# A change to a kernel

A Trainium2 kernel in raw Bass. Each change is traced through the code before it is run; then its result is given, and at the end why.

## The inputs

From the reference program:

~~~python
D_MODEL = 1024
BATCH = 1
SEQ = 2048
DEPTH = 2
DEC_BATCH = 1
DEC_SEQ = 32
PAST_LEN = 512
CHUNK = 64
EPS = 1e-6
H_A = 4
DK_A = 64
DV_A = 128
GATE_RANK_A = 16
GATE_NORM_A = 16.0
W_A = H_A * DV_A
H_B = 8
KVH_B = 2
G_B = H_B // KVH_B
HD_B = 64
W_B = H_B * HD_B
WINDOW = 128
WINDOW_CHUNKS = WINDOW // CHUNK
N_BUCKETS = 32
MAX_DISTANCE = 128
D_INNER_C = 2 * D_MODEL
P_C = 64
H_C = D_INNER_C // P_C
G_C = 4
HPG_C = H_C // G_C
N_C = 128
CONV_W = 4
CONV_DIM = D_INNER_C + 2 * G_C * N_C
N_AB = (DEPTH + 1) // 2
N_CL = DEPTH // 2
SPLIT_AB = (H_A * DK_A, H_A * DK_A, W_A, GATE_RANK_A, W_A, W_B, KVH_B * HD_B, KVH_B * HD_B, W_B)
D_IN_AB = 2 * H_A * DK_A + 2 * W_A + GATE_RANK_A + 2 * W_B + 2 * KVH_B * HD_B
SPLIT_C = (D_INNER_C, CONV_DIM, H_C)
D_IN_C = D_INNER_C + CONV_DIM + H_C
kernel_name = 'hybrid_gla_swa_ssd_stream_step'
F32 = jnp.float32
_drawn_inputs = setup_inputs
def setup_inputs(seed: int = 0) -> dict:
    key = jax.random.key(seed)
    ks = jax.random.split(key, 32)
    def nrm(i, shape, scale):
        return jax.random.normal(ks[i], shape, F32) * scale
    win_rows = min(WINDOW, PAST_LEN)
    dt0 = jnp.exp(jax.random.uniform(ks[20], (N_CL, H_C), F32) * (math.log(0.1) - math.log(0.001)) + math.log(0.001))
    dt_bias = dt0 + jnp.log(-jnp.expm1(-dt0))
    return {
        'x_prompt': nrm(0, (BATCH, SEQ, D_MODEL), 1.0),
        'x_sample': nrm(1, (DEC_BATCH, DEC_SEQ, D_MODEL), 1.0),
        'cache_swa_k': nrm(2, (N_AB, DEC_BATCH, win_rows, KVH_B, HD_B), 1.0),
        'cache_swa_v': nrm(3, (N_AB, DEC_BATCH, win_rows, KVH_B, HD_B), 1.0),
        'state_gla': nrm(4, (N_AB, DEC_BATCH, H_A, DK_A, DV_A), 0.5),
        'state_ssd': nrm(5, (N_CL, DEC_BATCH, H_C, P_C, N_C), 0.5),
        'state_conv': nrm(6, (N_CL, DEC_BATCH, CONV_W - 1, CONV_DIM), 1.0),
        'rms_g': 1.0 + nrm(7, (DEPTH, D_MODEL), 0.02),
        'w_in_ab': nrm(8, (N_AB, D_MODEL, D_IN_AB), D_MODEL ** -0.5),
        'w_gate_up_a': nrm(9, (N_AB, GATE_RANK_A, H_A * DK_A), GATE_RANK_A ** -0.5),
        'b_gate_a': nrm(10, (N_AB, H_A * DK_A), 0.1),
        'g_out_a': 1.0 + nrm(11, (N_AB, DV_A), 0.02),
        'g_q_b': 1.0 + nrm(12, (N_AB, HD_B), 0.02),
        'g_k_b': 1.0 + nrm(13, (N_AB, HD_B), 0.02),
        'sink_b': nrm(14, (N_AB, H_B), 0.5),
        'rel_bias': nrm(15, (N_BUCKETS, H_B), 0.5),
        'w_out_ab': nrm(16, (N_AB, W_A + W_B, D_MODEL), (W_A + W_B) ** -0.5),
        'w_in_c': nrm(17, (N_CL, D_MODEL, D_IN_C), D_MODEL ** -0.5),
        'conv_w_c': nrm(18, (N_CL, CONV_W, CONV_DIM), CONV_W ** -0.5),
        'conv_b_c': nrm(19, (N_CL, CONV_DIM), 0.02),
        'dt_bias_c': dt_bias,
        'a_log_c': jnp.log(jax.random.uniform(ks[21], (N_CL, H_C), F32, 1.0, 16.0)),
        'd_skip_c': 1.0 + nrm(22, (N_CL, H_C), 0.1),
        'g_y_c': 1.0 + nrm(23, (N_CL, D_INNER_C), 0.02),
        'w_out_c': nrm(24, (N_CL, D_INNER_C, D_MODEL), D_INNER_C ** -0.5),
    }
def setup_inputs(seed=0):
    import zlib
    import numpy as np
    out = dict(_drawn_inputs(seed))
    spreads = {}
    factors = {'g_out_a': 4.422, 'g_q_b': 8.0, 'g_k_b': 2.836, 'sink_b': 8.0, 'g_y_c': 4.055}
    for name, (base, spread) in spreads.items():
        noise = np.random.default_rng([zlib.crc32(name.encode()), seed]).standard_normal(out[name].shape)
        drawn = base * np.exp(spread * noise) if base else spread * noise
        out[name] = jnp.asarray(drawn.astype(out[name].dtype))
    for name, factor in factors.items():
        out[name] = (out[name] * factor).astype(out[name].dtype)
    return out
~~~

## The kernel

This version passes the check below. Parts that the changes do not touch are left out, as marked.

~~~python
from contextlib import ExitStack
import numpy as np
import concourse.bass as bass
from concourse import mybir
ALU = mybir.AluOpType
ACT = mybir.ActivationFunctionType
AX = mybir.AxisListType
F32 = mybir.dt.float32
U32 = mybir.dt.uint32
F32R = mybir.dt.float32r
P = 128
DM = 1024
KT = DM // P
# ... lines 14 to 16 left out
HA, DK, DV, RANK = 4, 64, 128, 16
# ... lines 18 to 25 left out
QA, KA, VA = 0, HA * DK, 2 * HA * DK
GL = VA + HA * DV
ZA = GL + RANK
QB = ZA + HA * DV
# ... lines 30 to 39 left out
A_V1, A_KV = VA + 256, QB
A_VG = 256 + RANK
A_W = QB + 2 * P
# ... lines 43 to 70 left out
def bc(ap, n):
    a, b = ap.shape
    return ap.unsqueeze(2).to_broadcast([a, b, n])
# ... lines 74 to 90 left out
def program(nc, a, o):
    ctx = ExitStack()
    with ctx:
        psum = [ctx.enter_context(nc.psum_tensor(f"bank{i}", [P, 512], F32)) for i in range(8)]
# ... lines 95 to 98 left out
        c["causal"] = sb("causal", [P, P])
# ... lines 100 to 110 left out
        d["skew"] = nc.dram_tensor("skew", [P, HB, REL], F32).ap()
# ... lines 112 to 129 left out
        with ExitStack() as ab:
            w = {"region": region}
            w["raw_b"], w["wout_low"] = two_views(nc, ab, "wb_raw", "wout_low_ab", [P, KT, DM])
            with ExitStack() as gla:
                w["wup"] = sb("wup", [RANK, HA * DK], gla)
                w["xin"] = sb("xin", [P, DM], gla)
                w["raw_a"], w["wa_low"] = two_views(nc, gla, "wa_raw", "wa_low", [P, KT, A_W])
# ... lines 137 to 142 left out
def setup(nc, a, c, d, w, psum):
    with ExitStack() as ctx:
# ... lines 145 to 158 left out
        def weights(eng, k):
            raw = w["raw_a"][:, k, :]
            eng.dma_start(raw[:, 0:QB], wv[k][:, 0:QB]).then_inc(c["wa_in"][k], 16)
            eng.dma_start(raw[:, QB:A_W], wv[k][:, KB:ZB]).then_inc(c["wa_in"][k], 16)
        r128 = "(r p) -> r p"
        params = (
# ... lines 165 to 182 left out
            (c["causal"][:, :], a["c_causal"]),
# ... lines 184 to 193 left out
        def _(dve):
# ... lines 195 to 199 left out
            for k, (dst, n) in enumerate(((c["vec"], V_ROWS), (c["convw"], TAPS * CT), (c["convs"], 3 * CT))):
# ... lines 201 to 207 left out
            nc.vector.tensor_scalar(c["acol"][:, :], c["acol"][:, :], -1.0, None, ALU.mult)
            dve.wait_ge(s["cols_copied"], 1)
            nc.vector.tensor_scalar(c["vec"][:, V_GQ:V_GQ + 1], c["vec"][:, V_GQ:V_GQ + 1], HD ** -0.5, None, ALU.mult)
        @block.scalar
        def _(act):
            for dst, src in params[1::2]:
                act.dma_start(dst, src).then_inc(s["params_in"], 16)
            act.dma_start(w["wup"][:, :], a["w_gate_up_a"][0]).then_inc(c["wa_in"][0], 16)
            for k in range(1, KT, 2):
                weights(act, k)
            act.wait_ge(s["params_in"], 16 * n_in)
            nc.scalar.activation(c["acol"][:, :], alog[:, :], ACT.Exp).then_inc(s["exp_a"], 1)
            act.wait_ge(s["offsets_copied"], HB)
            act.dma_start(d["skew"], frep).then_inc(c["skew_out"], 16)
        @block.tensor
        def _(pe):
            pe.wait_ge(s["params_in"], 16 * n_in)
            pe.wait_ge(s["table_spread"], 1)
            for h in range(HB):
                nc.tensor.matmul(psum[h][:, 0:REL], trep[:, h, :], onehot[:, :], start=True, stop=True).then_inc(s["offsets_full"], 1)
            for k, (src, n) in enumerate(((rows, V_ROWS), (wrows, TAPS * CT), (srows, 3 * CT))):
                pe.wait_ge(s["offsets_copied"], k + 1)
                nc.tensor.transpose(psum[k][:, 0:n], src[:, :], c["ident"][0:n, 0:n]).then_inc(s["cols_full"], 1)
    return s
class Tile:
    def __init__(self, t, odd=0):
        self.t, self.fixed = t, isinstance(t, int)
        self.buf = (t if self.fixed else odd) % 2
        self.sample = self.fixed and t == 0
        self.R = DEC if self.sample else P
        self.nth2 = t + 2 - self.buf
def tiles(start, step, end, eng):
    start(Tile(0), Tile(1))
    step(Tile(0), Tile(1), Tile(2))
    step(Tile(1), Tile(2), Tile(3))
    with eng.Fori(2, NT - 3, 2) as t:
        for i in range(2):
            step(Tile(t + i, i), Tile(t + i + 1, 1 + i), Tile(t + i + 2, i))
    step(Tile(NT - 3), Tile(NT - 2), Tile(NT - 1))
    step(Tile(NT - 2), Tile(NT - 1), None)
    end(Tile(NT - 1))
def since(eng, sem, x, back, n=1):
    if not x.fixed or x.t >= back:
        eng.wait_ge(sem, n * (x.t - back + 1))
def layer_gla(nc, a, o, c, d, w, psum):
    with ExitStack() as ctx:
        def sb(name, shape, dtype=F32):
            return ctx.enter_context(nc.sbuf_tensor(name, shape, dtype))
        wup, xin, raw_a, wl = w["wup"], w["xin"], w["raw_a"], w["wa_low"]
        spare, n_a = w["region"][0], KT * A_W
        wh = w["region"][1][:, 0:n_a].rearrange("p (k n) -> p k n", k=KT)
        xn = spare[:, n_a:n_a + DM]
        hh = [sb(f"hT_high{i}", [P, KT, P], F32R) for i in range(2)]
        hl = [sb(f"hT_low{i}", [P, KT, P], F32R) for i in range(2)]
        qk = spare[:, n_a + DM:n_a + DM + 512]
        vg = [sb(f"v_tok{i}", [P, 512 + A_VG]) for i in range(2)]
        glow = sb("glow", [RANK, P])
        lsp = spare[:, n_a + DM + 512:n_a + DM + 768].rearrange("p (j r) -> p j r", j=2)
        bcum = sb("bcum", [P, 2, P])
        bsc = sb("bsc", [P, 4, 2])
        ebl = sb("ebl", [P, 2, 2])
        eq = sb("eq", [P, 2, P])
        ek = sb("ek", [P, 2, P])
        ekd = sb("ekd", [P, 2, P])
        qz = sb("qz", [P, HA, P])
        kd = sb("kd", [P, 2, P])
        attm = sb("attm", [P, HA, P])
        za = [sb(f"za{i}", [P, HA * DV]) for i in range(2)]
        sq = sb("o_squares", [P, DV])
        oh, ol = sb("oa_high", [P, 4, P], F32R), sb("oa_low", [P, 4, P], F32R)
        st = sb("st", [P, 64])
        S = [sb("S_sample", [P, 2, DV]), sb("S_prompt", [P, 2, DV])]
        Sc = sb("S_scaled", [P, 2, DV])
        s = names(nc, "gla", """w_high w_low s0_in hT_out0 hT_out1 kv_out0 kv_out1 oa_out s_out
            act_x act_g act_o dve_x dve_g dve_o init0
            ssq_x var_x rs_x rstd_x xn_made h_full h_high h_low
            qk_full qk_copied vg_full v0_full vg_copied v0_copied glt_full glow_copied qkt_full
            gup_full g_abs g_ln b_scal eb_made q_made s_scaled kd_full kd_copied att_full att_copied
            za_full za_tanh za_made o_full o_sq o_var o_ln oa_made sup_full s_new oat_full oat_high oat_low""")
        block = ctx.enter_context(nc.Block())
# ... lines 288 to 295 stand in the diff
            wv = a["w_in_ab"][0].rearrange("(k p) n -> k p n", p=P)
            def next_weights():
                sp.wait_ge(c["skew_out"], 16)
                for k in range(KT):
                    raw = w["raw_b"][:, k, :]
                    sp.dma_start(raw[:, 0:512], wv[k][:, QB:KB]).then_inc(c["wb_in"][k], 16)
                    sp.dma_start(raw[:, 512:DM], wv[k][:, ZB:D_AB]).then_inc(c["wb_in"][k], 16)
            def load_x(x):
                sp.wait_ge(s["xn_made"], x.t)
                sp.dma_start(xin[0:x.R, :], xp[x.t - 1]).then_inc(c["x_in"], 16)
            def store_h(x):
                sp.wait_ge(s["h_low"], 2 * x.t + 2)
                for dst, src in ((d["hh"], hh), (d["hl"], hl)):
                    sp.dma_start(dst[x.t].rearrange("p (k r) -> p k r", k=KT)[:, :, 0:x.R],
                                 src[x.buf][:, :, 0:x.R].bitcast(F32)).then_inc(hT_out[x.buf], 16)
            def store_kv(x):
                sp.wait_ge(s["v0_copied"], x.t + 1)
                sp.dma_start(d["kv"][x.t][0:x.R, :], vg[x.buf][0:x.R, 256:512]).then_inc(kv_out[x.buf], 16)
            def store_oa(x):
                sp.wait_ge(s["oat_low"], x.t + 1)
                for dst, src in ((d["oah"], oh), (d["oal"], ol)):
                    sp.dma_start(dst[x.t].rearrange("p (k r) -> p k r", k=4)[:, :, 0:x.R],
                                 src[:, :, 0:x.R].bitcast(F32)).then_inc(s["oa_out"], 16)
            def start(x, n):
                sp.dma_start(S[0][:, :, :], a["state_gla"][0, 0].rearrange("(j h) k v -> (h k) j v", h=2)).then_inc(s["s0_in"], 16)
                load_x(n)
                store_h(x)
                store_kv(x)
                store_h(n)
                next_weights()
            def step(x, n, m):
                if m is not None:
                    load_x(m)
                store_kv(n)
                if m is not None:
                    store_h(m)
                store_oa(x)
            def end(x):
                store_oa(x)
                sp.wait_ge(s["s_new"], NT)
                for k, dst in enumerate((o["gla_sample"], o["gla_prompt"])):
                    sp.dma_start(dst[0, 0].rearrange("(j h) k v -> (h k) j v", h=2), S[k][:, :, :]).then_inc(s["s_out"], 16)
            tiles(start, step, end, sp)
            sp.wait_ge(s["s_out"], 32)
            sp.wait_ge(s["oa_out"], 32 * NT)
            for i in range(2):
                sp.wait_ge(hT_out[i], 32 * ((NT + 1 - i) // 2))
                sp.wait_ge(kv_out[i], 16 * ((NT + 1 - i) // 2))
        @block.gpsimd
        def _(pool):
            nc.gpsimd.memset(qz[:, :, :], 0.0).then_inc(s["init0"], 1)
            nc.gpsimd.memset(attm[:, :, :], 0.0).then_inc(s["init0"], 1)
            nc.gpsimd.memset(S[1][:, :, :], 0.0).then_inc(s["init0"], 1)
        @block.scalar
        def _(act):
            A = nc.scalar.activation
            cx, cg, co = (Chain(act, y) for y in (s["act_x"], s["act_g"], s["act_o"]))
            def weights_high():
                for k in range(KT):
                    act.wait_ge(w_in[k], 32 if k else 48)
                    A(wh[:, k, :], raw_a[:, k, :], ACT.Copy, scale=c["vec"][:, V_RMS0 + k:V_RMS0 + k + 1]).then_inc(s["w_high"], 1)
            def norm_x(x):
                t, R = x.t, x.R
                cx.tile(t)
                act.wait_ge(c["x_in"], 16 * t + 16)
                since(act, s["h_full"], x, 1, 2)
                A(xn[0:R, :], xin[0:R, :], ACT.Square, accum_out=st[0:R, 0:1]).then_inc(s["ssq_x"], 1)
                act.wait_ge(s["var_x"], t + 1)
                cx(A(st[0:R, 2:3], st[0:R, 1:2], ACT.Ln))
                A(st[0:R, 3:4], st[0:R, 2:3], ACT.Exp, scale=-0.5).then_inc(s["rs_x"], 1)
                act.wait_ge(s["rstd_x"], t + 1)
                A(xn[0:R, :], xin[0:R, :], ACT.Copy, scale=st[0:R, 5:6]).then_inc(s["xn_made"], 1)
            def high(x):
                since(act, s["za_full"], x, 2)
                if not x.fixed or x.t >= 2:
                    act.wait_ge(hT_out[x.buf], 16 * (x.nth2 - 2))
                for i in range(2):
                    act.wait_ge(s["h_full"], 2 * x.t + i + 1)
                    A(hh[x.buf][:, 4 * i:4 * i + 4, 0:x.R], B_H[i][:, :].rearrange("p (k r) -> p k r", k=4)[:, :, 0:x.R],
                      ACT.Copy).then_inc(s["h_high"], 1)
# ... lines 376 to 379 left out
            def values(x):
# ... lines 381 to 384 left out
                act.wait_ge(s["v0_full"], x.t + 1)
                if not x.fixed or x.t >= 2:
                    act.wait_ge(kv_out[x.buf], 8 * (x.nth2 - 2))
                A(vg[x.buf][0:R, 0:512], B_V0[0:R, :], ACT.Copy).then_inc(s["v0_copied"], 1)
# ... lines 389 to 401 left out
            def decays(x):
# ... lines 403 to 407 left out
                for j in range(2):
                    A(eq[:, j, 0:R], bcum[:, j, 0:R], ACT.Exp, scale=1 / 16.0, bias=bsc[:, 0, j:j + 1])
                    A(ek[:, j, 0:R], bcum[:, j, 0:R], ACT.Exp, scale=-1 / 16.0, bias=bsc[:, 1, j:j + 1])
# ... lines 411 to 422 left out
            def squares(x):
# ... lines 424 to 426 left out
                for h in range(HA):
                    ins = A(sq[0:R, :], B_O[0:R, h * DV:(h + 1) * DV], ACT.Square, accum_out=st[0:R, 8 + h:9 + h])
                    if h < HA - 1:
# ... lines 430 to 436 left out
            def out_high(x):
                act.wait_ge(s["oat_full"], x.t + 1)
                since(act, s["oa_out"], x, 1, 32)
                A(oh[:, :, 0:x.R], B_OAT[:, :].rearrange("p (k r) -> p k r", k=4)[:, :, 0:x.R], ACT.Copy,
# ... lines 441 to 460 left out
                gate_low(n)
                squares(x)
                gate_logs(n)
                norm_o(x)
                if m is not None:
                    high(m)
                decays(n)
                gate_exp(n)
                out_high(x)
            def end(x):
                keys_turned(x)
                squares(x)
                norm_o(x)
                out_high(x)
            tiles(start, step, end, act)
        @block.vector
        def _(dve):
            V = nc.vector
            cx, cg, co = (Chain(dve, y) for y in (s["dve_x"], s["dve_g"], s["dve_o"]))
            def newton(link, y, v, tmp, out):
                link(V.scalar_tensor_tensor(tmp, y, -0.5, y, ALU.mult, ALU.mult))
                link(V.tensor_tensor(tmp, tmp, v, ALU.mult))
                return V.scalar_tensor_tensor(out, tmp, 1.5, y, ALU.add, ALU.mult)
            def weights_low():
                for k in range(KT):
                    dve.wait_ge(s["w_high"], k + 1)
                    V.scalar_tensor_tensor(wl[:, k, :], raw_a[:, k, :], c["vec"][:, V_RMS0 + k:V_RMS0 + k + 1],
                                           wh[:, k, :].bitcast(F32), ALU.mult, ALU.subtract).then_inc(s["w_low"], 1)
            def norm_x(x):
                t, R = x.t, x.R
                cx.tile(t)
                dve.wait_ge(s["ssq_x"], t + 1)
                V.tensor_scalar(st[0:R, 1:2], st[0:R, 0:1], 1.0 / DM, EPS, ALU.mult, ALU.add).then_inc(s["var_x"], 1)
                dve.wait_ge(s["rs_x"], t + 1)
                newton(cx, st[0:R, 3:4], st[0:R, 1:2], st[0:R, 4:5], st[0:R, 5:6]).then_inc(s["rstd_x"], 1)
            def low(x):
                for i in range(2):
                    dve.wait_ge(s["h_high"], 2 * x.t + i + 1)
                    V.tensor_tensor(hl[x.buf][:, 4 * i:4 * i + 4, 0:x.R],
                                    B_H[i][:, :].rearrange("p (k r) -> p k r", k=4)[:, :, 0:x.R],
                                    hh[x.buf][:, 4 * i:4 * i + 4, 0:x.R].bitcast(F32), ALU.subtract).then_inc(s["h_low"], 1)
            def gate_sums(x):
                t, R = x.t, x.R
                cg.tile(t)
                dve.wait_ge(s["g_abs"], t + 1)
                for j in range(2):
                    cg(V.tensor_scalar(bcum[:, j, 0:R], B_G[:, (j + 1) * P:(j + 1) * P + R],
                                       c["vec"][:, V_BG + j:V_BG + j + 1], 0.0, ALU.add, ALU.min))
                dve.wait_ge(s["g_ln"], t + 1)
                for j in range(2):
                    cg(V.tensor_tensor_scan(bcum[:, j, 0:R], bcum[:, j, 0:R], lsp[:, j, 0:R], 0.0, ALU.add, ALU.subtract))
                mid = R // 2 - 1
                V.tensor_scalar(bsc[:, 0, :], bcum[:, :, mid], -1 / 16.0, None, ALU.mult)
                V.tensor_scalar(bsc[:, 1, :], bcum[:, :, mid], 1 / 16.0, None, ALU.mult)
                V.tensor_scalar(bsc[:, 2, :], bcum[:, :, R - 1], 1 / 16.0, None, ALU.mult).then_inc(s["b_scal"], 1)
            def decayed(x):
                t, R = x.t, x.R
                dve.wait_ge(s["eb_made"], t + 1)
                dve.wait_ge(s["qkt_full"], t + 1)
                since(dve, s["o_full"], x, 1)
                qt = B_QKT[:, :].rearrange("p (j r) -> p j r", j=4)
                q4 = qz[:, :, :].rearrange("p (j e) r -> p j e r", e=2)
                for e, (lo, hi) in enumerate(((0, DK), (DK, P))):
                    V.scalar_tensor_tensor(q4[lo:hi, :, e, 0:R], qt[lo:hi, 0:2, 0:R], DK ** -0.5,
                                           eq[lo:hi, :, 0:R], ALU.mult, ALU.mult)
                V.tensor_tensor(ek[:, :, 0:R], qt[:, 2:4, 0:R], ek[:, :, 0:R], ALU.mult)
                V.tensor_tensor(ekd[:, :, 0:R], qt[:, 2:4, 0:R], ekd[:, :, 0:R], ALU.mult).then_inc(s["q_made"], 1)
                St = S[0] if x.sample else S[1]
                if x.sample:
                    dve.wait_ge(s["s0_in"], 16)
                if not x.fixed or t > 1:
                    dve.wait_ge(s["s_new"], t)
                for j in range(2):
                    ins = V.tensor_scalar(Sc[:, j, :], St[:, j, :], ebl[:, 0, j:j + 1], None, ALU.mult)
                ins.then_inc(s["s_scaled"], 1)
            def gate_made(x):
                dve.wait_ge(s["za_tanh"], x.t + 1)
                zt = za[x.buf][0:x.R, :]
                V.scalar_tensor_tensor(zt, zt, 1.0, B_ZA[0:x.R, :], ALU.add, ALU.mult).then_inc(s["za_made"], 1)
            def masked(x):
# ... lines 541 to 549 stand in the diff
                for j in range(2):
                    for e, (lo, hi) in enumerate(((0, DK), (DK, P))):
                        ins = V.scalar_tensor_tensor(St[lo:hi, j, :], St[lo:hi, j, :], ebl[lo:hi, 1, j:j + 1],
                                                     B_SUP[lo:hi, 2 * P * j + e * DV:2 * P * j + (e + 1) * DV],
                                                     ALU.mult, ALU.add)
                ins.then_inc(s["s_new"], 1)
            def variance_o(x):
                R = x.R
                dve.wait_ge(s["o_sq"], x.t + 1)
                V.tensor_scalar(st[0:R, 12:16], st[0:R, 8:12], 1.0 / DV, EPS, ALU.mult, ALU.add).then_inc(s["o_var"], 1)
            def gated(x):
                R = x.R
                co.tile(x.t)
                dve.wait_ge(s["o_ln"], x.t + 1)
                co(newton(co, st[0:R, 20:24], st[0:R, 12:16], st[0:R, 16:20], st[0:R, 54:58]))
                zt = za[x.buf]
                z3 = zt[0:R, :].rearrange("p (h v) -> p h v", h=HA)
                co(V.tensor_tensor(z3, z3, bc(st[0:R, 54:58], DV), ALU.mult))
                V.tensor_tensor(zt[0:R, :], zt[0:R, :], B_O[0:R, :], ALU.mult).then_inc(s["oa_made"], 1)
            def out_low(x):
                dve.wait_ge(s["oat_high"], x.t + 1)
                V.scalar_tensor_tensor(ol[:, :, 0:x.R], B_OAT[:, :].rearrange("p (k r) -> p k r", k=4)[:, :, 0:x.R],
                                       c["vec"][:, V_GO:V_GO + 1], oh[:, :, 0:x.R].bitcast(F32),
                                       ALU.mult, ALU.subtract).then_inc(s["oat_low"], 1)
            def start(x, n):
                dve.wait_ge(s["init0"], 3)
                norm_x(x)
                low(x)
                weights_low()
                norm_x(n)
                gate_sums(x)
                low(n)
                decayed(x)
                gate_made(x)
            def step(x, n, m):
                dve.wait_ge(s["q_made"], x.t + 1)
                if m is not None:
                    norm_x(m)
                masked(x)
                state(x)
                variance_o(x)
                gate_sums(n)
                gated(x)
                if m is not None:
                    low(m)
                decayed(n)
                gate_made(n)
                out_low(x)
            def end(x):
                masked(x)
                state(x)
                variance_o(x)
                gated(x)
                out_low(x)
            tiles(start, step, end, dve)
        @block.tensor
        def _(pe):
            M, T = nc.tensor.matmul, nc.tensor.transpose
            def project(out, x, col, n, full):
                for k in range(KT):
                    if x.sample:
                        pe.wait_ge(s["w_low"], k + 1)
                    for p, (h, wt) in enumerate(((hh, wh), (hh, wl), (hl, wh))):
                        ins = M(out, h[x.buf][:, k, 0:x.R], wt[:, k, col:col + n],
                                start=(k == 0 and p == 0), stop=(k == KT - 1 and p == 2))
                ins.then_inc(full, 1)
            def turn_x(x):
                pe.wait_ge(s["xn_made"], x.t + 1)
                since(pe, s["vg_copied"], x, 1)
                since(pe, s["v0_copied"], x, 1)
                for k in range(KT):
                    ins = T(B_H[k // 4][:, (k % 4) * P:(k % 4) * P + x.R], xn[0:x.R, k * P:(k + 1) * P], c["ident"][0:x.R, 0:x.R])
                    if k % 4 == 3:
                        ins.then_inc(s["h_full"], 1)
            def queries_keys(x):
                since(pe, s["za_made"], x, 1)
                project(B_QK[0:x.R, :], x, 0, 512, s["qk_full"])
            def attention(x):
# ... lines 628 to 639 stand in the diff
            def values_gate(x):
                pe.wait_ge(s["h_low"], 2 * x.t + 2)
                project(B_VG[0:x.R, 0:A_VG], x, A_V1, A_VG, s["vg_full"])
# ... lines 643 to 651 stand in the diff
                T(B_G[0:RANK, 0:x.R], vg[x.buf][0:x.R, 512 + 256:512 + A_VG], c["ident"][0:x.R, 0:x.R]).then_inc(s["glt_full"], 1)
            def turn_qk(x):
                pe.wait_ge(s["qk_copied"], x.t + 1)
                since(pe, s["q_made"], x, 1)
                for j in range(4):
                    ins = T(B_QKT[:, j * P:j * P + x.R], qk[0:x.R, j * P:(j + 1) * P], c["ident"][0:x.R, 0:x.R])
                ins.then_inc(s["qkt_full"], 1)
            def gate_up(x):
                pe.wait_ge(s["glow_copied"], x.t + 1)
                for j in range(2):
                    ins = M(B_G[:, (j + 1) * P:(j + 1) * P + x.R], wup[:, j * P:(j + 1) * P], glow[:, 0:x.R], start=True, stop=True)
                ins.then_inc(s["gup_full"], 1)
            def outputs(x):
                R = x.R
                pe.wait_ge(s["v0_copied"], x.t + 1)
                pe.wait_ge(s["s_scaled"], x.t + 1)
                pe.wait_ge(s["att_copied"], x.t + 1)
                since(pe, s["oa_made"], x, 1)
                for h in range(HA):
                    out = B_O[0:R, h * DV:(h + 1) * DV]
                    M(out, attm[0:R, h, 0:R], v_of(x, h), start=True, stop=False)
                    ins = M(out, qz[:, h, 0:R], Sc[:, h // 2, :], start=False, stop=True)
                ins.then_inc(s["o_full"], 1)
                pe.wait_ge(s["kd_copied"], x.t + 1)
                for j in range(2):
                    ins = M(B_SUP[:, 2 * P * j:2 * P * (j + 1)], kd[0:R, j, :], vg[x.buf][0:R, 512 * j:512 * j + 256],
                            start=True, stop=True)
                ins.then_inc(s["sup_full"], 1)
            def gate(x):
                pe.wait_ge(s["qk_copied"], x.t + 1)
                project(B_ZA[0:x.R, :], x, ZA, 512, s["za_full"])
            def turn_oa(x):
# ... lines 684 to 689 stand in the diff
            def start(x, n):
                pe.wait_ge(s["init0"], 3)
                turn_x(x)
                values_gate(x)
                queries_keys(x)
                values(x)
                gate_low(x)
                turn_qk(x)
                gate_up(x)
                turn_x(n)
                gate(x)
            def step(x, n, m):
                values_gate(n)
                queries_keys(n)
                attention(x)
                values(n)
                gate_low(n)
                outputs(x)
                turn_qk(n)
                gate_up(n)
                if m is not None:
                    turn_x(m)
                gate(n)
                turn_oa(x)
            def end(x):
                attention(x)
                outputs(x)
                turn_oa(x)
            tiles(start, step, end, pe)
    return s
def layer_swa(nc, a, o, c, d, w, psum):
    with ExitStack() as ctx:
        def sb(name, shape, dtype=F32):
            return ctx.enter_context(nc.sbuf_tensor(name, shape, dtype))
        bias = sb("bias", [P, HB, 2 * P])
        wdt = sb("wdt", [P, KT, HC])
        wh, wl = [w["region"][1][:, i * KT * DM:(i + 1) * KT * DM].rearrange("p (k n) -> p k n", k=KT) for i in range(2)]
        xh, xl, xr, zr = c_weights(w["region"])
        vh, vl = sb("wout_high_ab", [P, KT, DM], F32R), w["wout_low"]
        raw = w["raw_b"]
        hh, hl = sb("h0T_high", [P, KT, P], F32R), sb("h0T_low", [P, KT, P], F32R)
        oh, ol = sb("oT_high", [P, KT, P], F32R), sb("oT_low", [P, KT, P], F32R)
        xn = sb("xn_b", [P, DM])
        x1 = sb("x1_t", [P, DM])
        band = xn[:, 0:2 * P]
        h1T = xn[:, :].rearrange("p (k r) -> p k r", k=KT)
        h1h, h1l = sb("h1T_high", [P, KT, P], F32R), sb("h1T_low", [P, KT, P], F32R)
        kvin = sb("kv_in", [P, 2 * P])
        zb = [sb(f"zb{i}", [P, HB * HD]) for i in range(2)]
        qn = sb("qn", [P, HB * HD])
        qT = sb("qT", [P, HB // 2, P])
        sqk = sb("sqk", [P, P])
        kdup = sb("kdup", [P, KVH, 2, HD])
        kz = sb("kz", [P, KVH, 2, 2 * P])
        vcur = sb("vcur", [P, KVH * HD])
        vprev = sb("vprev", [P, KVH * HD])
        sc = sb("sc", [P, HB, 2 * P])
        pT = sb("pT", [P, 2, 4, P])
        st = sb("st_b", [P, 64])
        st2 = sb("st2", [P, 64])
        st3 = sb("st3", [P, 32])
        dtw = sb("dtw", [HC, 3, P])
        dtac = sb("dtac", [HC, 2, P])
        dtok = sb("dtok_t", [P, 2 * HC])
        s = names(nc, "swa", """wo_in0 wo_in1 wo_in2 wo_in3 wo_in4 wo_in5 wo_in6 wo_in7 bias_in bias_made bprev_out bprev_in wdt_made w_high w_low kcache_in h_in kv_in oa_in x1_in fin_out x1_out hT_out dt_out
            act_q act_p act_n act_dt dve_q dve_k dve_m dve_d dve_n dve_dt
            init0 kcache_full kcache_kept pool_step kv_shifted bias_set
            qb_full qb_sq q_summed kv_sq v_copied qb_var qb_ln qn_made kn_made qtr_full qT_made ktr_full kz_made
            zb_full zb_tanh zb_made sc_full sc_added mx_made p_made pt_full pt0_copied pt1_copied pv_full pv_taken
            otr_b ob_high ob_low out_full x1_made x1_sq x1_var x1_ln x1_rstd xn2_made h2_full h2_copied h2_high h2_half
            dt_full dt_abs dt_ln dtac_made dttr_full dtok_made""")
        block = ctx.enter_context(nc.Block())
        xp = a["x_prompt"][0].rearrange("(t r) m -> t r m", r=P)
        B_SC = psum[0:4]
        B_PT, B_PV, B_OTB, B_KT, B_QB, B_ZB, B_OUT = psum[0:4], psum[0:2], psum[2], psum[3], psum[4], psum[6], (psum[5], psum[7])
        B_QT, B_H2, B_DT, B_DTT = B_QB, (psum[5], psum[7]), psum[7], psum[7]
        wo_in = [s[f"wo_in{k}"] for k in range(KT)]
        @block.sync
        def _(sp):
            wo = a["w_out_ab"][0].rearrange("(k p) n -> k p n", p=P)
# ... lines 770 to 802 left out
            def start(x, n):
# ... lines 804 to 809 left out
                flat = d["skew"].rearrange("q h m -> (q h m)")
                skewed = bass.AP(flat.tensor, flat.offset + P - 1, [[HB * REL - 1, P], [REL, HB], [1, 2 * P]])
# ... lines 812 to 857 left out
        def _(pool):
# ... lines 859 to 861 left out
            nc.gpsimd.tensor_tensor(bias[:, :, :], bias[:, :, :],
                                    band.unsqueeze(1).to_broadcast([P, HB, 2 * P]), ALU.add).then_inc(s["bias_made"], 1)
# ... lines 864 to 1025 left out
        def _(dve):
# ... lines 1027 to 1151 left out
            def window_in(x):
# ... lines 1153 to 1166 left out
                for e in range(2):
                    ins = V.tensor_tensor(kdup[0:R, :, e, :], ks,
                                          c["gk"][0:R, :].unsqueeze(1).to_broadcast([R, KVH, HD]), ALU.mult)
# ... lines 1170 to 1239 left out
        def _(pe):
            M, T = nc.tensor.matmul, nc.tensor.transpose
            def project(out, x, col, full, lo=0, hi=KT):
                for k in range(lo, hi):
                    if x.sample:
                        pe.wait_ge(s["w_low"], k + 1)
                    for p, (h, wt) in enumerate(((hh, wh), (hh, wl), (hl, wh))):
                        ins = M(out, h[:, k, 0:x.R], wt[:, k, col:col + 512],
                                start=(k == 0 and p == 0), stop=(k == KT - 1 and p == 2))
                if hi == KT:
                    ins.then_inc(full, 1)
            def queries(x):
                pe.wait_ge(s["h_in"], 32 * x.t + 32)
                since(pe, s["qT_made"], x, 1)
                project(B_QB[0:x.R, :], x, 0, s["qb_full"])
            def gate(x, lo=0, hi=KT):
                if lo == 0:
                    since(pe, s["zb_made"], x, 1)
                project(B_ZB[0:x.R, :], x, 512, s["zb_full"], lo, hi)
            def scores(x):
# ... lines 1260 to 1264 left out
                for j in range(2):
                    for pr in (2 * j, 2 * j + 1):
                        for e, (lo, hi) in enumerate(((0, HD), (HD, P))):
                            out = B_SC[2 * j + e][0:R, 2 * P * (pr % 2):2 * P * (pr % 2) + nk]
                            ins = M(out, qT[lo:hi, pr, 0:R], kz[lo:hi, j, e, 0:nk], start=True, stop=True)
# ... lines 1270 to 1279 left out
            def weighted(x, half):
# ... lines 1281 to 1284 left out
                for h in range(4):
                    out = B_PV[half][0:R, h * P:(h + 1) * P]
                    M(out, pT[:, 0, h, 0:R], vprev[:, :], start=True, stop=False)
                    ins = M(out, pT[0:R, 1, h, 0:R], vcur[0:R, :], start=False, stop=True)
                ins.then_inc(s["pv_full"], 1)
            def partial(x, n, lo, hi):
                for k in range(lo, hi):
                    if x.sample:
                        pe.wait_ge(s["w_low"], KT + k + 1)
                    for p, (y, wt) in enumerate(((oh, vh), (oh, vl), (ol, vh))):
                        ins = M(B_OUT[n][0:x.R, :], y[:, k, 0:x.R], wt[:, k, 512 * n:512 * n + 512],
                                start=(k == 0 and p == 0), stop=(k == KT - 1 and p == 2))
                return ins
            def output_start(x, n, lo, hi):
# ... lines 1299 to 1303 left out
                partial(x, n, lo, hi)
# ... lines 1305 to 1322 left out
            def steps_in(x):
# ... lines 1324 to 1327 left out
                for k in range(KT):
                    ins = M(B_DT[0:HC, 0:R], wdt[:, k, :], h1T[:, k, 0:R], start=(k == 0), stop=(k == KT - 1))
# ... lines 1330 to 1402 left out
def layer_c(nc, a, o, c, d, region, wc, psum):
    with ExitStack() as ctx:
# ... lines 1405 to 1445 left out
        class Half:
            def __init__(self, g, v, odd, first, par):
                self.g, self.v, self.first, self.par = g, v, first, par
                self.slots = (3, 4, 5) if odd else (0, 1, 2)
                self.lo = self.slots[0]
# ... lines 1451 to 1556 left out
        def _(pool):
            copy = nc.gpsimd.tensor_copy
            parts = lambda g, odd: ((3, 6, 4 * g + 1),) if odd else ((0, 1, 16 + g), (1, 2, 20 + g), (2, 3, 4 * g))
            tail = lambda k, lo, hi, ct: c["tails"][:, k, :, ct:ct + hi - lo].rearrange("p j c -> p c j")
            def fresh(g, odd):
                for lo, hi, ct in parts(g, odd):
                    copy(ub[:, lo:hi, 0:3], c["convs"][:, :].rearrange("p (j c) -> p c j", j=3)[:, ct:ct + hi - lo, :])
# ... lines 1564 to 1571 left out
            for g in range(GC):
                for odd in range(2):
                    turned(16 * g + odd, odd)
                    for lo, hi, ct in parts(g, odd):
                        copy(tail(0, lo, hi, ct), ub[:, lo:hi, DEC:DEC + 3])
# ... lines 1577 to 1581 left out
                for odd in range(2):
                    turned(16 * g + NT - 3 + odd, odd)
                    for lo, hi, ct in parts(g, odd):
                        ins = copy(tail(1, lo, hi, ct), ub[:, lo:hi, UW - 3:UW])
# ... lines 1586 to 1591 left out
        def _(act):
# ... lines 1593 to 1599 left out
            def channels(h):
                v = h.v
                act.wait_ge(s["tail_set"], v + 1)
                if h.first:
                    for n, i in enumerate(h.slots):
# ... lines 1605 to 1607 left out
                else:
                    act.wait_ge(s["uj_full"], 3 * v + 2)
                    A(ub[:, h.lo:h.lo + 2, UP:UW], B_U[0][:, :].rearrange("p (j r) -> p j r", j=2), ACT.Copy).then_inc(s["uj_made"], 2)
                    act.wait_ge(s["uj_full"], 3 * v + 3)
                    A(ub[:, h.lo + 2, UP:UW], B_U[1][:, 0:2 * P], ACT.Copy).then_inc(s["uj_made"], 1)
# ... lines 1613 to 1621 left out
            def tanh(h):
# ... lines 1623 to 1625 left out
                A(th[:, :, h.c0:AW], acc[h.par][:, h.lo:h.lo + 3, h.c0:AW], ACT.Tanh).then_inc(s["x_tanh"], 1)
# ... lines 1627 to 1689 left out
        def _(dve):
# ... lines 1691 to 1723 left out
            def activated(h):
                dve.wait_ge(s["x_tanh"], h.v + 1)
                y = acc[h.par][:, h.lo:h.lo + 3, h.c0:AW]
# ... lines 1727 to 1760 left out
            def scan(x, before, nxt):
# ... lines 1762 to 1767 left out
                V.tensor_tensor(cbm[0:R, 0:R], B_CB[0:R, P:P + R], c["causal"][0:R, 0:R], ALU.mult).then_inc(s["cbm_made"], 1)
# ... lines 1769 to 1773 left out
                V.tensor_tensor(ed[0:R, :, 0:R], ed[0:R, :, 0:R], cbm[0:R, 0:R].unsqueeze(1).to_broadcast([R, HPG, R]),
# ... lines 1775 to 1842 left out
        def _(pe):
            M, T = nc.tensor.matmul, nc.tensor.transpose
# ... lines 1845 to 1857 left out
            def gate(x, before):
                done(pe, s["zs_made"], before)
                for k in range(KT):
                    if x.sample:
                        pe.wait_ge(s["zw_low"], KT * x.g + k + 1)
                    for p, (h, wt) in enumerate(((hh, zh), (hh, zl), (hl, zh))):
                        ins = M(B_Z[0:x.R, :], h[x.par][:, k, x.hoff:x.hoff + x.R], wt[:, k, :], start=(k == 0 and p == 0), stop=(k == KT - 1 and p == 2))
                ins.then_inc(s["z_full"], 1)
            def slot(h, i, out):
                col = SLOT_W[i]
                for k in range(KT):
                    if h.first and i == 0:
                        pe.wait_ge(c["x_low"], KT * h.g + k + 1)
                    for p, (y, wt) in enumerate(((hh, xh), (hh, xl), (hl, xh))):
                        ins = M(out, wt[:, k, col:col + P], y[h.par][:, k, h.h0:h.h0 + h.n], start=(k == 0 and p == 0), stop=(k == KT - 1 and p == 2))
                return ins
            def channels(h, x, part):
                v = h.v
                if part == 0:
                    if h.lo == 0:
# ... lines 1878 to 1890 left out
                elif part == 0:
                    slot(h, h.lo, B_U[0][:, 0:2 * P])
                    slot(h, h.lo + 1, B_U[0][:, 2 * P:4 * P]).then_inc(s["uj_full"], 2)
                else:
                    slot(h, h.lo + 2, B_U[1][:, 0:2 * P]).then_inc(s["uj_full"], 1)
# ... lines 1896 to 1909 left out
            def step(cur, nxt, prv):
# ... lines 1911 to 1926 left out
                M(B_CB[0:R, P:P + R], y[:, 0, off:off + R], y[:, 1, off:off + R], start=True, stop=True).then_inc(s["cb_full"], 1)
                done(pe, s["inter_used"], prv)
                M(B_INTER[0:R, :], y[:, 1, off:off + R], ST[:, :], start=True, stop=True).then_inc(s["inter_full"], 1)
# ... lines 1930 to 1934 left out
                for n in range(HPG):
                    ins = M(B_INTRA[n // 4][0:R, (n % 4) * P:(n % 4 + 1) * P], ed[0:R, n, 0:R],
# ... lines 1937 to 1941 left out
                M(B_SUP[:, :], bt[0:R, :], xw[0:R, :], start=True, stop=True).then_inc(s["sup_full"], 1)
# ... lines 1943 to 1953 left out
def project_c(nc, a, o, c, d, region, wc, psum):
    with ExitStack() as ctx:
# ... lines 1956 to 1973 left out
        def _(sp):
# ... lines 1975 to 1996 left out
            for i, dst in enumerate((o["conv_sample"], o["conv_prompt"])):
# ... lines 1998 to 2048 left out
        def _(pe):
            def columns(x, n):
# ... lines 2051 to 2053 left out
                for k in range(K):
                    if x.sample:
                        pe.wait_ge(s["w_low"], K * n + k + 1)
                    for p, (y, wt) in enumerate(((yh[i], wh), (yh[i], wl), (yl[i], wh))):
                        ins = nc.tensor.matmul(B_SUM[i][n][0:R, :], y[:, k, 0:R], wt[:, k, :],
# ... lines 2059 to 2073 left out
_OUTS = [("y_prompt", (1, SEQ, DM)), ("y_sample", (1, DEC, DM)),
         ("gla_prompt", (1, 1, HA, DK, DV)), ("swa_k_prompt", (1, 1, WIN, KVH, HD)), ("swa_v_prompt", (1, 1, WIN, KVH, HD)),
         ("ssd_prompt", (1, 1, HC, PC, NC)), ("conv_prompt", (1, 1, TAPS - 1, CONV)),
         ("gla_sample", (1, 1, HA, DK, DV)), ("swa_k_sample", (1, 1, DEC, KVH, HD)), ("swa_v_sample", (1, 1, DEC, KVH, HD)),
# ... lines 2078 to 2101 left out
    ins = {n: nc.dram_tensor(f"in_{n}", v.shape, F32, kind="ExternalInput").ap() for n, v in arrays.items()}
# ... lines 2103 to 2106 left out
~~~

## The check

Each version is built for the chip and then run in the instruction-level simulator with its race detector on. The run must end, and the outputs must be finite and agree with the reference within bounds. A version can fail by a data race, a semaphore race, a deadlock, NaN or inf, wrong values, a read of memory that it has not written, or a refusal by the build. The simulator fills memory that was never written with NaN and refuses most reads of bytes that still belong to an earlier tile. The race detector takes semaphore waits and drains, with what follows from them, as order. Queue order serves between TensorE's matmuls and transposes, except in the row-tile case below; on another engine it does not order a compute instruction's write after an earlier compute instruction's read, whatever the distance. It also counts as data races, when nothing orders them, two engines on one PSUM bank and 32-partition quadrant, reads included; two matmuls from different row tiles of one tiling mode into one bank and quadrant; and two Pool instructions in which different Q7 cores both read or both write the same 16 partitions, the cores being counted from each operand's start partition. A wait on an engine's compute instruction covers its earlier compute instructions. Most reads of SBUF or PSUM bytes last written under another tensor's name are refused, padding included.

## Change 1, to the kernel above

~~~diff
--- before.py
+++ after.py
@@ -288,8 +288,13 @@
         xp = a["x_prompt"][0].rearrange("(t r) m -> t r m", r=P)
         B_O, B_OAT, B_QK, B_V0, B_VG, B_G, B_ATT, B_QKT = psum
         B_KD, B_ZA, B_SUP, B_H = B_OAT, B_QK, B_ATT, (B_V0, B_VG)
+        att_of = lambda j, e: (B_ATT, B_OAT)[e][:, (2 * e + j) * P:(2 * e + j + 1) * P]
         v_of = lambda x, h: vg[x.buf][0:x.R, (0, 128, 512, 640)[h]:(0, 128, 512, 640)[h] + DV]
         w_in = c["wa_in"]
+        def two_runs(wt, k):
+            flat, apart = wt[:, :, :].rearrange("p k n -> p (k n)"), A_KV - VA
+            lo, at = (k * A_W + VA, 0) if k < KT - 1 else (k * A_W + A_KV + 256 - 2 * apart, apart - 256)
+            return flat[:, lo:lo + 2 * apart].rearrange("p (i n) -> p i n", i=2)[:, :, at:at + 256]
         hT_out, kv_out = (s["hT_out0"], s["hT_out1"]), (s["kv_out0"], s["kv_out1"])
         @block.sync
         def _(sp):
@@ -541,9 +546,12 @@
                 R = x.R
                 dve.wait_ge(s["init0"], 3)
                 dve.wait_ge(s["att_full"], x.t + 1)
-                V.copy_predicated(attm[0:R, :, 0:R],
-                                  c["causal"][0:R, 0:R].bitcast(U32).unsqueeze(1).to_broadcast([R, HA, R]),
-                                  B_ATT[0:R, :].rearrange("p (h r) -> p h r", h=HA)[:, :, 0:R]).then_inc(s["att_copied"], 1)
+                a4 = attm[:, :, :].rearrange("p (j e) r -> p j e r", e=2)
+                for e, bank in enumerate((B_ATT, B_OAT)):
+                    ins = V.copy_predicated(a4[0:R, :, e, 0:R],
+                                            c["causal"][0:R, 0:R].bitcast(U32).unsqueeze(1).to_broadcast([R, 2, R]),
+                                            bank[0:R, 2 * e * P:2 * (e + 1) * P].rearrange("p (j r) -> p j r", j=2)[:, :, 0:R])
+                ins.then_inc(s["att_copied"], 1)
             def state(x):
                 St = S[0] if x.sample else S[1]
                 dve.wait_ge(s["sup_full"], x.t + 1)
@@ -628,12 +636,11 @@
                 R = x.R
                 pe.wait_ge(s["q_made"], x.t + 1)
                 since(pe, s["s_new"], x, 1)
+                since(pe, s["oat_low"], x, 1)
                 for j in range(2):
-                    for e in range(2):
-                        ins = M(B_ATT[0:R, (2 * j + e) * P:(2 * j + e) * P + R], ek[:, j, 0:R], qz[:, 2 * j + e, 0:R],
-                                start=True, stop=True)
+                    for e, (lo, hi) in enumerate(((0, DK), (DK, P))):
+                        ins = M(att_of(j, e)[0:R, 0:R], ek[lo:hi, j, 0:R], qz[lo:hi, 2 * j + e, 0:R], start=True, stop=True)
                 ins.then_inc(s["att_full"], 1)
-                since(pe, s["oat_low"], x, 1)
                 for j in range(2):
                     ins = T(B_KD[0:R, j * P:(j + 1) * P], ekd[:, j, 0:R], c["ident"][:, :])
                 ins.then_inc(s["kd_full"], 1)
@@ -643,9 +650,10 @@
             def values(x):
                 for k in range(KT):
                     for p, (h, wt) in enumerate(((hh, wh), (hh, wl), (hl, wh))):
-                        M(B_V0[0:x.R, 0:256], h[x.buf][:, k, 0:x.R], wt[:, k, VA:VA + 256],
-                          start=(k == 0 and p == 0), stop=(k == KT - 1 and p == 2))
-                project(B_V0[0:x.R, 256:512], x, A_KV, 256, s["v0_full"])
+                        runs = two_runs(wt, k)
+                        ins = M(B_V0[0:x.R, :].rearrange("p (i n) -> p i n", i=2), h[x.buf][:, k, 0:x.R], runs,
+                                start=(k == 0 and p == 0), stop=(k == KT - 1 and p == 2))
+                ins.then_inc(s["v0_full"], 1)
             def gate_low(x):
                 pe.wait_ge(s["vg_copied"], x.t + 1)
                 since(pe, s["b_scal"], x, 1)
@@ -684,6 +692,7 @@
                 R = x.R
                 pe.wait_ge(s["oa_made"], x.t + 1)
                 pe.wait_ge(s["kd_copied"], x.t + 1)
+                pe.wait_ge(s["att_copied"], x.t + 1)
                 for k in range(4):
                     ins = T(B_OAT[:, k * P:k * P + R], za[x.buf][0:R, k * P:(k + 1) * P], c["ident"][0:R, 0:R])
                 ins.then_inc(s["oat_full"], 1)
~~~

### Trace

1. Hunks in order.
 - Names: `att_of` places the attention product of head 2j+e in `B_ATT` (e=0) or `B_OAT` (e=1). `two_runs` builds a two-run view of a weight slab.
 - `masked`: one `copy_predicated` becomes two, reading `B_ATT` and then `B_OAT`, with `att_copied` raised by the second.
 - `attention`: four K=128 matmuls become K=64 ones on partitions 0:64 and 64:128. The `oat_low` wait moves ahead of them.
 - `values`: two groups into `B_V0` become one 512-column group, and `project`'s `w_low` waits go with it.
 - `turn_oa`: gains a wait on `att_copied`.

2. Does `two_runs` name the right columns? VA=512, GL=1024, ZA=1040, A_KV=QB=1552, A_W=1808, so `apart`=1040.
 - k=0: flat 512:2592, split as 2×1040, first 256 of each, gives 512:768 and 1552:1808. These are the old slices.
 - k=6: the slice ends at 10848+512+2080=13440, below 8×1808=14464.
 - k=7: lo=12656+1808-2080=12384 and `at`=784, so the runs start at 13168=12656+512 and 14208=12656+1552. The slice ends at 14464 exactly.
 The values are right and in bounds.

3. Is the wide matmul legal and correctly accumulated? Moving is [128, 2, 256], 512 columns, and the output is the whole 2 KiB bank `B_V0`. The Trainium skill's PSUM page allows one bank, 512 fp32, per matmul. Start is given only at k=0, p=0 and stop only at k=7, p=2, so one group of 24 matmuls owns the bank. Output run 0 is the VA part and run 1 is the key/value part, matching `vg[x.buf][0:R, 0:512]` and `store_kv`'s 256:512. `v0_full` still rises once per tile.

4. Are the dropped `w_low` waits needed? `start` on PE runs `values_gate(x)`, `queries_keys(x)`, then `values(x)`. For the sample tile `values_gate` already waits for `w_low` k+1 up to 8 through `project`, and for `h_low`. Those waits stand on the same queue ahead of `values`. Reuse of `B_V0` is guarded in `turn_x` by `since(pe, s["v0_copied"], x, 1)`. Nothing is lost.

5. Are the K=64 products equal to the old ones? `decayed` writes `q4[lo:hi, :, e, 0:R]`, and the other half of each head's `qz` is the zero from the Pool memset. Head 2j+e therefore has its nonzero part exactly in lo:hi, so the dropped rows contributed zero. Both operands start at partition 0 or 64, which are legal row positions.

6. Do two row tiles of one mode meet in one bank?
 - e=0 goes to `B_ATT` columns 0:128 and 128:256, both from rows 0:64.
 - e=1 goes to `B_OAT` columns 256:384 and 384:512, both from rows 64:128.
 The two row halves are in separate banks. The `B_KD` transposes that follow in `B_OAT` contract over all 128 rows, which is another mode, and land in columns 0:256, apart from the e=1 products. They may clear the bank's written-bits but not its data, and the e=1 groups are already closed. No row-tile fault follows here.

7. Does `masked` read the right places? e=0 reads `B_ATT` 0:256 as (j r), and e=1 reads `B_OAT` 256:512 as (j r). The destination `a4[0:R, :, e, 0:R]` is heads e and 2+e. The mask is [R, 2, R]. Indices agree with `att_of`. Both copies are DVE instructions with one PSUM input each, and their outputs are disjoint.

8. Is `B_OAT` free before the e=1 matmuls? `since(pe, s["oat_low"], x, 1)` now precedes them. `oat_low` is raised by DVE after `oat_high`, so the previous tile's ACT and DVE reads of `B_OAT` are both finished. In `turn_oa`, `wait_ge(s["att_copied"], x.t + 1)` holds the overwriting transposes behind the DVE reads. Those two ends close.

9. What about the middle: who else touches `B_OAT` between `att_full` and `att_copied`? PE order in `attention(x)` is: four matmuls, `ins.then_inc(s["att_full"], 1)`, then at once `T(B_KD[0:R, j * P:(j + 1) * P], ekd[:, j, 0:R], ...)` twice, then `kd_full`. `B_KD` is `B_OAT`. No wait stands between `att_full` and the transposes. On DVE, `masked` waits only for `init0` ≥ 3 and `att_full` ≥ x.t+1, then reads `B_ATT` and `B_OAT` 256:512 on partitions 0:R. The PE writes are to `B_OAT` 0:256 on the same partitions 0:R. Before the change DVE read only `B_ATT`, so it never met this bank here.

10. Could another DVE wait cover the transposes? In a middle step DVE runs `norm_x(m)` before `masked(x)`, waiting on ACT's `ssq_x` and `rs_x`. Whether ACT had passed `kd_full` by then depends on ACT's `step` opening, which is left out. The `end` path does not need those lines. For x=NT-1, `end` on DVE is `masked(x)` directly. The preceding DVE work is `step(NT-2)` with m None, which ends with `gate_sums`, `gated`, `decayed(n)`, `gate_made(n)`, `out_low(NT-2)`. The transposes of tile NT-1 come after PE's wait for `oat_low` ≥ NT-1, which `out_low(NT-2)` itself raises. So every earlier DVE wait is satisfied before they can be issued, and none can cover them. The only later waits are `init0` ≥ 3 and `att_full` ≥ NT, both raised before them.
 In the other direction, the transposes wait for nothing raised by `masked(NT-1)`. The `att_copied` wait comes in `outputs`, after both transposes. The pair is unordered on every schedule.

11. Is disjoint-column use enough? The Trainium skill's PSUM page says a collision goes by bank and 32-partition quadrant, whatever the columns, with TensorE writing against VectorE reading included. The check counts the same. With R=128 all four quadrants of `B_OAT` are shared. ACT's copy of `B_KD` into `kd` is a further possible partner for the DVE read, but its lines are left out and it is not needed.

12. Weighing: the values, indices and accumulation groups hold, and the added waits form no cycle. Behind DVE's earlier work, `att_copied` depends on `init0` and `att_full`, and PE reaches `turn_oa` after already waiting for it in `outputs`. The fault is the unordered pair on `B_OAT`: the `B_KD` transposes against the second `copy_predicated`, certain in `end` and possibly met in earlier tiles. The forecast is a PSUM bank conflict reported as a data race.

Verdict before the run: it fails with a data race (chance of passing: 4 in 100).

### Result

The version failed with a data race.

~~~text
PsumBankConflict: PSUM bank conflict (core 0): DVE READ(bank1) and the earlier PE WRITE(bank1) both use PSUM bank 1, partitions 0-31, and nothing orders them: the earlier instruction is PE instruction #184 and engine DVE is only synchronized with PE instructions through #182.
Prior Instruction I-1573 :  PE Matmult out=[dt.float32@bank1_set+128:[[512, 32], [1, 128]]] in=[dt.float32@ident_set:[[128, 128], [1, 128]], dt.float32@ekd_set+128:[[256, 128], [1, 32]]] start_tensor_calc=True stop_tensor_calc=True is_transpose=True tile_size=(128, 32) tile_position=(0, 0)  update:S[gla_kd_full]++1
Current Instruction I-941 : DVE CopyPredicated out=[dt.float32@attm_set+128:[[512, 32], [256, 2], [1, 32]]] in=[dt.uint32@causal_set:[[128, 32], [0, 2], [1, 32]], dt.float32@bank1_set+256:[[512, 32], [128, 2], [1, 32]]]  update:S[gla_att_copied]++1
~~~

## Trying a fix

Step 9 found it, with step 11's ACT partner: `bank1` is `B_OAT`; I-1573 (#184) is the second `B_KD` transpose, raising `gla_kd_full`; I-941 is the e=1 copy, synchronized only through #182. R=32 marks the sample tile. `kd_copied` orders the read after both `B_KD` users.

~~~diff
--- before.py
+++ after.py
@@ -547,4 +547,5 @@
                 dve.wait_ge(s["init0"], 3)
                 dve.wait_ge(s["att_full"], x.t + 1)
+                dve.wait_ge(s["kd_copied"], x.t + 1)
                 a4 = attm[:, :, :].rearrange("p (j e) r -> p j e r", e=2)
                 for e, bank in enumerate((B_ATT, B_OAT)):
~~~

The ACT copy follows `kd_full`, so `kd_copied` at x.t + 1 orders the masked reads after both transposes and that copy; `turn_oa` still waits for `att_copied`. The new risk is a cycle: ACT's `keys_turned(x)` likely stands before `gate_low(n)`, needing nothing from `masked(x)`, and DVE finishes `norm_x(m)` first. PE raises `kd_full` without needing `att_copied`. A left-out line could still hide a dependence or a second fault, but that seems unlikely. Chance of passing: 88 in 100.

The patched version passed the check.

The run confirms that `masked` now reads without a conflict and that no cycle forms; it was not run on a chip. The patch cures the fault. That the ACT copy follows `kd_full` rests on left-out lines, though `outputs` and `turn_oa` use `kd_copied` that way. The first `copy_predicated` reads only `B_ATT` and gives up its possible overlap with the transposes; the wait could stand before the second copy alone.

## Why change 1 failed

The rule that decides the case stands in the check's text and on the Trainium skill's PSUM page: two engines conflict by bank and 32-partition quadrant, not by address, so disjoint columns do not help. Before the change `masked` read only `B_ATT`, and the `B_KD` transposes had `B_OAT` without a DVE reader beside them.

A chip would be harmed too if the accesses overlap: that page gives error 1004 and mostly wrong data for colliding reads. That was not run on a chip.

The trace in hindsight. The forecast was right. Steps 9 and 11 decided it, the first by the missing wait and the second by the bank and quadrant rule. Step 10 left open, because ACT's `step` opening is left out, whether DVE's `norm_x(m)` waits could cover earlier tiles; the message settles it for tile 0. Its own finding, for the last tile, rested on printed lines; the failing run stopped before that tile. Step 11's further partner, ACT's copy of `B_KD` beside the DVE read, is likely but was not reported; the patched version makes DVE wait for `kd_copied`. Its passing run used the same `two_runs` code, which fits steps 2 to 4.

To carry over. When a change moves a matmul result into a PSUM bank that has another use, list every write that its engine issues after the completion increment and before the reader's own increment is awaited, and every other engine's access to that bank in the same span, and compare by bank and quadrant, not by columns.
